# Forming two of the four Strassen-Winograd weight sums with accumulating GpSimd DMAs, with new slot rotation, load order and semaphores

A Trainium2 kernel in raw Bass, reviewed for correctness before it was run.

## The reference

~~~python
import math
import jax, jax.numpy as jnp
from jax import lax
import numpy as np
D_MODEL = 2048
BATCH = 1
SEQ = 512
DEPTH = 1
CHUNK = 64
D_MIX = D_MODEL
SB_HEADS = 8
SB_HEAD_DIM = 128
D_SB = SB_HEADS * SB_HEAD_DIM
POOL_WINDOWS = (2, 4, 8, 16)
POOL_GROUPS = len(POOL_WINDOWS)
D_POOL = D_MIX - D_SB
POOL_GROUP = D_POOL // POOL_GROUPS
D_IN = 4 * D_SB + 2 * D_POOL
Q_BLOCK = 128
EPS = 1e-6
kernel_name = "hybrid_stickbreak_pool_block"
def _rmsnorm(x, gain):
    x32 = x.astype(jnp.float32)
    y = x32 * lax.rsqrt(jnp.mean(x32 * x32, axis=-1, keepdims=True) + EPS)
    return (y * gain.astype(jnp.float32)).astype(x.dtype)
def _stick_breaking(q, k, v):
    b, h, s, dh = q.shape
    nb = s // Q_BLOCK
    scale = 1.0 / math.sqrt(dh)
    k_pos = jnp.arange(s, dtype=jnp.int32)
    q_blocks = q.reshape(b, h, nb, Q_BLOCK, dh).transpose(2, 0, 1, 3, 4)
    starts = jnp.arange(nb, dtype=jnp.int32) * Q_BLOCK
    def block(args):
        q_blk, start = args
        q_pos = start + jnp.arange(Q_BLOCK, dtype=jnp.int32)
        z = jnp.einsum('bhqd,bhkd->bhqk', q_blk, k,
                       preferred_element_type=jnp.float32) * scale
        mask = k_pos[None, :] < q_pos[:, None]
        log_keep = jnp.where(mask, jax.nn.log_sigmoid(-z), 0.0)
        log_after = lax.cumsum(log_keep, axis=3, reverse=True) - log_keep
        a = jnp.where(mask, jnp.exp(jax.nn.log_sigmoid(z) + log_after), 0.0)
        return jnp.einsum('bhqk,bhkd->bhqd', a.astype(v.dtype), v)
    out = lax.map(block, (q_blocks, starts))
    return out.transpose(1, 2, 0, 3, 4).reshape(b, h, s, dh)
def _multiscale_pool(u, w_pool, pool_scale):
    b, s, _ = u.shape
    u32 = u.astype(jnp.float32)
    c = jnp.cumsum(u32, axis=1)
    t = jnp.arange(s, dtype=jnp.int32)
    outs = []
    for g, w in enumerate(POOL_WINDOWS):
        sl = slice(g * POOL_GROUP, (g + 1) * POOL_GROUP)
        cg = c[:, :, sl]
        lag = jnp.pad(cg[:, :s - w], ((0, 0), (w, 0), (0, 0)))
        count = jnp.minimum(t + 1, w).astype(jnp.float32)[None, :, None]
        mixed = (cg - lag) / count - u32[:, :, sl]
        outs.append(jnp.einsum('bsc,cd->bsd', mixed, w_pool[g].astype(jnp.float32)))
    y = jnp.concatenate(outs, axis=-1) * pool_scale.astype(jnp.float32)
    return y.astype(u.dtype)
def setup_inputs(seed: int = 0) -> dict:
    key = jax.random.key(seed)
    ks = jax.random.split(key, 8)
    x = jax.random.normal(ks[0], (BATCH, SEQ, D_MODEL), jnp.float32)
    pre_norm_gain = 1.0 + 0.05 * jax.random.normal(ks[1], (DEPTH, D_MODEL), jnp.float32)
    w_in = jax.random.normal(ks[2], (DEPTH, D_MODEL, D_IN), jnp.float32) * D_MODEL ** -0.5
    w_pool = jax.random.normal(ks[3], (DEPTH, POOL_GROUPS, POOL_GROUP, POOL_GROUP), jnp.float32) * POOL_GROUP ** -0.5
    pool_scale = 1.0 + 0.1 * jax.random.normal(ks[4], (DEPTH, D_POOL), jnp.float32)
    w_out = jax.random.normal(ks[5], (DEPTH, D_MIX, D_MODEL), jnp.float32) * D_MIX ** -0.5
    post_norm_gain = 1.0 + 0.05 * jax.random.normal(ks[6], (DEPTH, D_MODEL), jnp.float32)
    return {"x": x, "pre_norm_gain": pre_norm_gain, "w_in": w_in, "w_pool": w_pool,
            "pool_scale": pool_scale, "w_out": w_out, "post_norm_gain": post_norm_gain}
def reference(x, pre_norm_gain, w_in, w_pool, pool_scale, w_out, post_norm_gain):
    b, s, _ = x.shape
    split_at = [D_SB, 2 * D_SB, 3 * D_SB, 4 * D_SB, 4 * D_SB + D_POOL]
    h = x
    for layer in range(DEPTH):
        hn = _rmsnorm(h, pre_norm_gain[layer])
        proj = jnp.einsum('bsd,de->bse', hn, w_in[layer])
        q, k, v, g_a, u_b, g_b = jnp.split(proj, split_at, axis=-1)
        def heads(t):
            return t.reshape(b, s, SB_HEADS, SB_HEAD_DIM).transpose(0, 2, 1, 3)
        y_a = _stick_breaking(heads(q), heads(k), heads(v))
        y_a = y_a.transpose(0, 2, 1, 3).reshape(b, s, D_SB) * jax.nn.silu(g_a)
        y_b = _multiscale_pool(u_b, w_pool[layer], pool_scale[layer]) * jax.nn.silu(g_b)
        mix = jnp.concatenate([y_a, y_b], axis=-1)
        out = jnp.einsum('bse,ed->bsd', mix, w_out[layer])
        h = h + _rmsnorm(out, post_norm_gain[layer])
    return h
_drawn_inputs = setup_inputs
def setup_inputs(seed=0):
    import zlib
    import numpy as np
    out = dict(_drawn_inputs(seed))
    spreads = {}
    factors = {}
    for name, (base, spread) in spreads.items():
        noise = np.random.default_rng([zlib.crc32(name.encode()), seed]).standard_normal(out[name].shape)
        drawn = base * np.exp(spread * noise) if base else spread * noise
        out[name] = __import__('jax').numpy.asarray(drawn.astype(out[name].dtype))
    for name, factor in factors.items():
        out[name] = (out[name] * factor).astype(out[name].dtype)
    return out
~~~

## The kernel before

This version passed the check below.

Parts that the change does not touch are left out, as marked.

~~~python
from contextlib import ExitStack
import concourse.bass as bass
from concourse import mybir
F32 = mybir.dt.float32
F32R = mybir.dt.float32r
ACT = mybir.ActivationFunctionType
ALU = mybir.AluOpType
AX_X = mybir.AxisListType.X
P = 128
BANK = 512
SEQ = 512
D = 2048
KT = D // P
HEADS = 8
HD = 128
D_SB = HEADS * HD
GROUPS = 4
WINDOWS = (2, 4, 8, 16)
MAX_WINDOW = WINDOWS[-1]
TT = SEQ // P
CHUNK = 2048
KC = CHUNK // BANK
KK = KT // KC
PER_HEAD = 5
HEAD_CHUNKS = PER_HEAD * HEADS
OUT_CHUNKS = (D // BANK) * KK
SCALE = float(HD) ** -0.5
EPS = 1e-6
WIDTH = [SEQ - P * b for b in range(TT)]
START = [0, BANK, 2 * BANK, BANK + WIDTH[1]]
TRI_COLS = sum(WIDTH)
PRODUCTS = 7
A11, R1, S2, S4, S3, A12, A22 = range(PRODUCTS)
HALF = SEQ // 2
KH = KT // 2
OPERAND = KH * HALF
QUARTER = KH * P
UNITS = HEAD_CHUNKS // 2
UNIT_KINDS = PER_HEAD
LAST_UNIT = UNITS - 1
V_STEPS = KT
V_ORDER = [k + half for k in range(KH) for half in (0, KH)]
STEPS = V_STEPS + PRODUCTS * UNITS
RAW_SLOTS = 7
HI_SLOTS = 3
X_SLOTS = 4
ROLE = [[2, 6, 0, 4, 3, 5, 1]]
for _u in range(1, UNITS):
    _r = ROLE[-1]
    ROLE.append([_r[0], _r[4], _r[5], _r[2], _r[1], _r[3], _r[6]])
OUT_KK = (0, 2, 3, 1)
MIX_ORDER = (0, 1, 2, 3, 8, 9, 10, 11, 12, 13, 4, 5, 6, 14, 15, 7)
OUT_HALVES = 2 * OUT_CHUNKS
ROW_HALVES = 2 * TT
OUT_SLOTS = 4
def step_of(u, p):
    return V_STEPS + PRODUCTS * u + p
def half_slot(j):
    return ROLE[LAST_UNIT][j % RAW_SLOTS]
def slot_turns():
    landed = [0] * RAW_SLOTS
    turn = {}
    def lands(key, slot):
        landed[slot] += 1
        turn[key] = 16 * landed[slot]
    for i in range(1, V_STEPS):
        lands(("v", i), i % RAW_SLOTS)
    for u in range(UNITS):
        for p in (0, 4, 3, 5):
            lands((u, p), ROLE[u][p])
    for j in range(OUT_HALVES + ROW_HALVES):
        lands(("half", j), half_slot(j))
    return turn
TURN = slot_turns()
def hybrid_layer(nc, xT, x, pre_gain, w_v, w_heads, w_pool, pool_scale, w_out, post_gain, out):
    with ExitStack() as ctx:
        def sb(name, shape, dt=F32, scope=ctx):
            return scope.enter_context(nc.sbuf_tensor(name, shape, dt))
        def sem(name):
            return ctx.enter_context(nc.semaphore(name))
        rstd_dram = nc.dram_tensor("rstd_dram", (SEQ,), F32, kind="Internal").ap()
        with ExitStack() as early:
            fill = sb("fill", [P, P], scope=early)
        a_hi = sb("a_hi", [P, PRODUCTS * OPERAND], F32R)
        with ExitStack() as early:
            sb("x_rows_pad", [P, 3 * OPERAND], scope=early)
            x_rows = sb("x_rows", [P, TT * D], scope=early)
        a_lo = sb("a_lo", [P, PRODUCTS * OPERAND], F32R)
        mix = sb("mix", [P, KT * SEQ])
        with ExitStack() as heads:
            raw = sb("raw", [P, RAW_SLOTS * QUARTER], scope=heads)
        with ExitStack() as heads:
            raw_lo = sb("raw_lo", [P, RAW_SLOTS * QUARTER], F32R, heads)
            post_gain_rows = sb("post_gain_rows", [P, D], scope=heads)
        sb("raw_kept", [P, RAW_SLOTS * QUARTER])
        w_hi = sb("w_hi", [P, HI_SLOTS * QUARTER], F32R)
        neg_tri = sb("neg_tri", [P, P], F32R)
        neg_ones = sb("neg_ones", [P, P], F32R)
# ... lines 99 to 151 left out
        ps = ctx.enter_context(nc.psum_tensor("ps", [P, 8 * BANK], F32))
# ... lines 153 to 155 left out
        Y = 3
        ACC = 4
        POOL = 6
        V_BANK = ((ACC, ACC + 1, 2, 0), (1, Y, POOL, POOL + 1))
# ... lines 160 to 162 left out
        def rows_bank(dc, s):
            return bank((ACC if dc % 2 == 0 else 0) + s)
        gain_loaded = sem("gain_loaded")
        scale_loaded = sem("scale_loaded")
        rows_gain_loaded = sem("rows_gain_loaded")
        x_loaded = [sem(f"x_loaded{i}") for i in range(V_STEPS)]
        w0_loaded = [sem(f"w0_loaded{i}") for i in range(2)]
        raw_loaded = [sem(f"raw_loaded{i}") for i in range(RAW_SLOTS)]
        x_rows_loaded = [sem(f"x_rows_loaded{i}") for i in range(TT)]
        wp_loaded = sem("wp_loaded")
        out_stored = sem("out_stored")
        x_hi_done = sem("x_hi_done")
        x_split = sem("x_split")
        w0_hi_done = sem("w0_hi_done")
        w0_split = sem("w0_split")
        w_hi_done = sem("w_hi_done")
        w_split = sem("w_split")
        w_summed = sem("w_summed")
        step_done = sem("step_done")
        v_rows_done = sem("v_rows_done")
        v_drained = sem("v_drained")
        squared = sem("squared")
        ms_ready = sem("ms_ready")
        rstd_ready = sem("rstd_ready")
        rstd_sent = sem("rstd_sent")
        rstd_spread = sem("rstd_spread")
        rstd_col_loaded = sem("rstd_col_loaded")
        hn_done = sem("hn_done")
        a_summed = sem("a_summed")
        a_hi_done = sem("a_hi_done")
        a_split = sem("a_split")
        pool_const = sem("pool_const")
        vec_const = sem("vec_const")
        copied = sem("copied")
        combined = sem("combined")
        qk_hi_done = sem("qk_hi_done")
        qk_ready = sem("qk_ready")
# ... lines 200 to 202 left out
        z_ln = sem("z_ln")
        softplus_done = sem("softplus_done")
        softplus_masked = sem("softplus_masked")
        softplus_hi = sem("softplus_hi")
        softplus_ready = sem("softplus_ready")
# ... lines 208 to 211 left out
        logits_done = sem("logits_done")
        weights_exp = sem("weights_exp")
        weights_masked = sem("weights_masked")
        weights_hi = sem("weights_hi")
        weights_ready = sem("weights_ready")
# ... lines 217 to 244 left out
        POOL_CONSTS = 4
        FINAL_PIECES = 2
# ... lines 247 to 249 left out
        def mix_tile(k):
            return mix[:, k * SEQ:(k + 1) * SEQ]
        def raw_slot(t, slot):
            return t[:, slot * QUARTER:(slot + 1) * QUARTER]
        def hi_slot(g):
            return w_hi[:, g % HI_SLOTS * QUARTER:(g % HI_SLOTS + 1) * QUARTER]
        def step_slot(g):
            if g < V_STEPS:
                return g % RAW_SLOTS
            return ROLE[(g - V_STEPS) // PRODUCTS][(g - V_STEPS) % PRODUCTS]
        def out_weights(t, t3, slot):
            if slot == OUT_SLOTS - 1:
                return t3[:, :]
            return t[:, (4 + slot) * OPERAND:(5 + slot) * OPERAND]
        def unit_chunks(u):
            i, r = u // UNIT_KINDS, u % UNIT_KINDS
            h0, h1 = 2 * i, 2 * i + 1
# ... lines 267 to 272 left out
        def unit_tiles(u):
# ... lines 274 to 278 left out
            if r == 1:
                return mix_tile(HEADS + h0), mix_tile(HEADS + h1)
            return mix_tile(h), mix_tile(HEADS + h)
        def p0_copy(u):
            return work[:, 0:HALF] if u % UNIT_KINDS == 0 else unit_tiles(u)[0][:, 0:HALF]
        block = ctx.enter_context(nc.Block())
        @block.sync
        def _(sp):
# ... lines 287 to 296 left out
            def load_v(i):
                if i >= RAW_SLOTS:
                    sp.wait_ge(step_done, i - RAW_SLOTS + 1)
                slot = i % RAW_SLOTS
                sp.dma_start(raw_slot(raw, slot).rearrange("p (g c) -> p g c", g=2),
                             v_weights(i)).then_inc(raw_loaded[slot], 16)
            load_x(0)
            for g in range(2):
                sp.dma_start(raw[:, g * BANK:(g + 1) * BANK],
                             w_v[g * KK][:, 0:BANK]).then_inc(w0_loaded[g], 16)
            for i in (1, 2, 3):
                load_x(i)
                load_v(i)
                load_x_rows(i - 1)
            load_x_rows(3)
            for i in (4, 5, 6):
                load_x(i)
                load_v(i)
            sp.dma_start(pool_scale_col[:, :], pool_scale).then_inc(scale_loaded, 16)
            for i in range(7, V_STEPS):
                load_x(i)
                load_v(i)
            def load_b(u, p):
                n1, n2 = unit_chunks(u)
                n = n1 if p in (0, 5) else n2
                a = QUARTER if p in (3, 5) else 0
                slot = ROLE[u][p]
                sp.dma_start(raw_slot(raw, slot),
                             w_heads[n][:, a:a + QUARTER]).then_inc(raw_loaded[slot], 16)
            def load_wp(z):
                sp.dma_start(wp_raw[:, :], w_pool[z]).then_inc(wp_loaded, 16)
            for p, last in ((0, 9), (4, 10), (3, 11), (5, 12)):
                sp.wait_ge(step_done, last + 1)
                load_b(0, p)
            for u in range(LAST_UNIT):
                i, r = u // UNIT_KINDS, u % UNIT_KINDS
                if r == 3:
                    sp.wait_ge(y_done, 2 * i + 1)
                    load_wp(2 * i)
                for p, freed in ((0, 0), (4, 1), (3, 2), (5, 3)):
                    sp.wait_ge(step_done, step_of(u, freed) + 1)
                    if r == 3 and p == 5:
                        sp.wait_ge(pool_done, 2 * i + 1)
                        load_wp(2 * i + 1)
                    load_b(u + 1, p)
            def load_half(j):
                slot = half_slot(j)
                if j < OUT_HALVES:
                    src = w_out[KK * (j // 2 // KK) + OUT_KK[j // 2 % KK]]
                    b = j % 2
                else:
                    src, b = x[(j - OUT_HALVES) // 2], j % 2
                sp.dma_start(raw_slot(raw, slot),
                             src[:, b * QUARTER:(b + 1) * QUARTER]).then_inc(raw_loaded[slot], 16)
            for j in range(RAW_SLOTS):
                sp.wait_ge(step_done, step_of(LAST_UNIT, j) + 1)
                load_half(j)
            sp.dma_start(post_gain_rows[:, :],
                         post_gain.partition_broadcast(P)).then_inc(rows_gain_loaded, 16)
            for j in range(RAW_SLOTS, OUT_HALVES + RAW_SLOTS):
# ... lines 357 to 367 left out
        @block.scalar
        def _(act):
            act.dma_start(pre_gain_col[:, :], pre_gain).then_inc(gain_loaded, 16)
            act.preload_act_table_set("natural_log_exp_and_others")
            def x_hi_of(i):
                k = V_ORDER[i]
                act.wait_ge(x_loaded[i], 16)
                if i >= X_SLOTS:
                    act.wait_ge(step_done, i - X_SLOTS + 1)
                act.activation(x_hi[i % X_SLOTS][:, :], mix_tile(k), ACT.Copy,
                               scale=pre_gain_col[:, k:k + 1]).then_inc(x_hi_done, 1)
            def w_hi_of(g):
                u, p = (g - V_STEPS) // PRODUCTS, (g - V_STEPS) % PRODUCTS
                slot = step_slot(g)
                if g < V_STEPS:
                    act.wait_ge(raw_loaded[slot], TURN["v", g])
                elif p in (0, 3, 5):
                    act.wait_ge(raw_loaded[slot], TURN[u, p])
                else:
                    act.wait_ge(w_summed, 4 * u + (1, 2, 6, 4).index(p) + 1)
                if g >= HI_SLOTS:
                    act.wait_ge(step_done, g - HI_SLOTS + 1)
                act.activation(hi_slot(g), raw_slot(raw, slot), ACT.Copy).then_inc(w_hi_done, 1)
            def square_of(s):
                rows = x_rows[:, s * D:(s + 1) * D]
                act.wait_ge(x_rows_loaded[s], 16)
                act.activation(rows, rows, ACT.Square, accum_out=ss_col[:, s:s + 1]).then_inc(squared, 1)
            def pairs(t, q, half, tok):
                k = half * KH + 2 * q
                return t[:, k * SEQ:(k + 2) * SEQ].rearrange(
                    "p (k t) -> p k t", k=2)[:, :, tok * HALF:(tok + 1) * HALF]
            def operand(t, op, q):
                a = op * OPERAND + 2 * q * HALF
                return t[:, a:a + 2 * HALF]
            def split3(t):
                return t.rearrange("p (k t) -> p k t", k=2)
            def a_hi_of(q, op):
                dst = operand(a_hi, op, q)
                if op in (A11, A12, A22):
# ... lines 407 to 409 left out
                    return
                act.wait_ge(a_summed, 4 * q + (R1, S2, S3, S4).index(op) + 1)
                if op == S3:
                    act.activation(split3(dst), pairs(mix, q, 0, 1), ACT.Copy).then_inc(a_hi_done, 1)
# ... lines 414 to 416 left out
            def v_drain(g, s):
                if (s, g) == (TT - 1, 1):
                    act.wait_ge(step_done, V_STEPS)
                else:
                    act.wait_ge(v_rows_done, 2 * s + g + 1)
# ... lines 422 to 428 left out
            act.wait_ge(w0_loaded[0], 16)
            act.activation(w_hi[:, 0:BANK], raw[:, 0:BANK], ACT.Copy).then_inc(w0_hi_done, 1)
            act.wait_ge(w0_loaded[1], 16)
            act.activation(w_hi[:, BANK:2 * BANK], raw[:, BANK:2 * BANK], ACT.Copy).then_inc(w_hi_done, 1)
            for i in (1, 2, 3):
                x_hi_of(i)
# ... lines 435 to 468 left out
            def copy_out(u, p):
                act.wait_ge(step_done, step_of(u, p) + 1)
                src = product_bank(step_of(u, p))
                if p == 0:
                    if u % UNIT_KINDS in (2, 4):
                        act.wait_ge(v_ready, u // UNIT_KINDS * 2 + u % UNIT_KINDS // 2)
                    act.activation(p0_copy(u), src, ACT.Copy).then_inc(copied, 1)
                elif p == 1:
# ... lines 477 to 498 left out
            def softplus_hi_of(h):
                act.wait_ge(softplus_masked, 2 * h + 2)
                if h % 2 == 1:
                    act.wait_ge(pool_done, h + 1)
                act.activation(tri_hi[:, :], tri[:, :], ACT.Copy).then_inc(softplus_hi, 1)
            def weights_exp_of(h):
                act.wait_ge(logits_done, h + 1)
                act.activation(tri[:, :], scores, ACT.Exp).then_inc(weights_exp, 1)
            def weights_hi_of(h):
                act.wait_ge(weights_masked, 2 * h + 2)
                act.activation(tri_hi[:, :], tri[:, :], ACT.Copy).then_inc(weights_hi, 1)
            def v_hi_of(h):
# ... lines 511 to 539 left out
            def mix_hi_of(k):
                act.wait_ge(step_done, step_of(LAST_UNIT, k // 4) + 1)
                if k < HEADS:
                    act.wait_ge(y_free, k + 1)
                else:
                    act.wait_ge(pool_free, k - HEADS + 1)
                act.activation(a_hi[:, k * SEQ:(k + 1) * SEQ], mix_tile(k), ACT.Copy).then_inc(mix_hi_done, 1)
            def o_hi_of(n):
                if n < OUT_SLOTS - 1:
                    act.wait_ge(step_done, step_of(LAST_UNIT, 4 + n) + 1)
                elif n == OUT_SLOTS - 1:
                    act.wait_ge(y_done, HEADS)
                else:
                    act.wait_ge(o_chunk_done, n - OUT_SLOTS + 1)
                for b in range(2):
                    j = 2 * n + b
                    act.wait_ge(raw_loaded[half_slot(j)], TURN["half", j])
                    act.activation(out_weights(a_hi, o_hi3, n % OUT_SLOTS)[:, b * QUARTER:(b + 1) * QUARTER],
                                   raw_slot(raw, half_slot(j)), ACT.Copy).then_inc(o_hi_done, 1)
            for u in range(UNITS):
                i, r = u // UNIT_KINDS, u % UNIT_KINDS
# ... lines 561 to 658 left out
            def rows_square(s, dc):
                n = TT * dc + s
                if dc == 3:
                    act.wait_ge(rows_done, 3 * 3 + s + 1)
                elif s == TT - 1:
                    act.wait_ge(o_chunk_done, KK * (dc + 1))
                else:
# ... lines 666 to 670 left out
            for n in range(2, OUT_CHUNKS - KK):
                if n + 2 < OUT_CHUNKS - 1 and n > 1:
                    if n + 2 >= OUT_SLOTS:
                        o_hi_of(n + 2)
# ... lines 675 to 681 left out
                rows_square(s, TT - 1)
        @block.vector
        def _(dve):
            dve.memset(neg_half[:, :], -0.5).then_inc(vec_const, 1)
            dve.memset(ones_col[:, :], 1.0).then_inc(vec_const, 1)
            VEC = 2
            def x_lo_of(i):
                k = V_ORDER[i]
                dve.wait_ge(x_hi_done, i + 1)
                dve.scalar_tensor_tensor(x_lo[i % X_SLOTS][:, :], mix_tile(k), pre_gain_col[:, k:k + 1],
                                         x_hi[i % X_SLOTS][:, :].bitcast(F32),
                                         ALU.mult, ALU.subtract).then_inc(x_split, 1)
            def w_lo_of(g):
                dve.wait_ge(w_hi_done, g + 1)
                slot = step_slot(g)
                dve.tensor_tensor(raw_slot(raw_lo, slot), raw_slot(raw, slot), hi_slot(g).bitcast(F32),
                                  ALU.subtract).then_inc(w_split, 1)
            def w_sum(u, p):
                def landed(at):
                    dve.wait_ge(raw_loaded[ROLE[u][at]], TURN[u, at])
                if p == 1:
                    dve.wait_ge(step_done, step_of(u - 1, 4) + 1 if u else 14)
                    landed(0)
                    landed(4)
                    a, b, count = 0, 4, 1
                elif p == 2:
                    dve.wait_ge(step_done, step_of(u - 1, 5) + 1 if u else 15)
                    landed(3)
                    dve.wait_ge(w_summed, 4 * u + 1)
                    a, b = 1, 3
                elif p == 6:
                    dve.wait_ge(step_done, step_of(u - 1, 6) + 1 if u else 16)
                    landed(5)
                    dve.wait_ge(w_summed, 4 * u + 2)
                    a, b = 2, 5
                else:
                    a, b = 4, 3
                dve.tensor_tensor(raw_slot(raw, ROLE[u][p]), raw_slot(raw, ROLE[u][a]),
                                  raw_slot(raw, ROLE[u][b]), ALU.add).then_inc(w_summed, 1)
            def pairs(t, q, half, tok):
                k = half * KH + 2 * q
                return t[:, k * SEQ:(k + 2) * SEQ].rearrange(
                    "p (k t) -> p k t", k=2)[:, :, tok * HALF:(tok + 1) * HALF]
            def operand(t, op, q):
                a = op * OPERAND + 2 * q * HALF
                return t[:, a:a + 2 * HALF]
            def split3(t):
                return t.rearrange("p (k t) -> p k t", k=2)
            def hn_of(q):
                if q == 0:
                    dve.wait_ge(rstd_spread, 16)
                for k in (2 * q, 2 * q + 1, KH + 2 * q, KH + 2 * q + 1):
                    dve.scalar_tensor_tensor(mix_tile(k), mix_tile(k), pre_gain_col[:, k:k + 1],
                                             rstd_rows[:, :], ALU.mult, ALU.mult).then_inc(hn_done, 1)
                dve.wait_ge(hn_done, 4 * (q + 1))
# ... lines 737 to 765 left out
            dve.wait_ge(w0_hi_done, 1)
            dve.tensor_tensor(raw_lo[:, 0:BANK], raw[:, 0:BANK], w_hi[:, 0:BANK].bitcast(F32),
                              ALU.subtract).then_inc(w0_split, 1)
            dve.wait_ge(w_hi_done, 1)
            dve.tensor_tensor(raw_lo[:, BANK:2 * BANK], raw[:, BANK:2 * BANK],
                              w_hi[:, BANK:2 * BANK].bitcast(F32), ALU.subtract).then_inc(w_split, 1)
            for i in (1, 2, 3):
                x_lo_of(i)
                w_lo_of(i)
                if i == 2:
                    dve.wait_ge(pool_const, 1)
                    dve.reciprocal(positions[:, :], positions[:, :]).then_inc(vec_const, 1)
                    dve.wait_ge(vec_const, VEC + 1)
                    for g, w in enumerate(WINDOWS):
                        dve.tensor_scalar(count_fix[:, g * MAX_WINDOW:(g + 1) * MAX_WINDOW],
                                          positions[:, :], float(w), 1.0, ALU.mult,
                                          ALU.max).then_inc(vec_const, 1)
            dve.wait_ge(squared, TT)
            dve.tensor_scalar(ms_col[:, :], ss_col[:, :], 1.0 / D, EPS, ALU.mult,
                              ALU.add).then_inc(ms_ready, 1)
            x_lo_of(4)
            w_lo_of(4)
            for i in range(2, V_STEPS):
                if i + 3 < V_STEPS:
                    x_lo_of(i + 3)
                if i >= V_STEPS - 2:
                    w_sum(0, i - V_STEPS + 3)
                if i > 2:
                    w_lo_of(i + 2)
                q, part = (i - 4) // 3, (i - 4) % 3
                if i >= 4:
                    if part == 0:
                        hn_of(q)
                        a_lo_of(q, A11)
                    if part == 1:
                        a_sums(q)
                        a_lo_of(q, R1)
                        a_lo_of(q, S2)
                    if part == 2:
                        a_sum4(q)
                        a_lo_of(q, S4)
                        if i < V_STEPS - 1:
                            for op in (S3, A12, A22):
                                a_lo_of(q, op)
            def combine(u, p):
                n1, n2 = unit_tiles(u)
                dve.wait_ge(step_done, step_of(u, p) + 1)
                src = product_bank(step_of(u, p))
                if p == 3:
                    dve.wait_ge(copied, 4 * u + 3)
                    if u % UNIT_KINDS == 0 and u:
                        dve.wait_ge(y_done, u // UNIT_KINDS * 2)
                    if u % UNIT_KINDS in (2, 4):
                        dve.wait_ge(u_mixed, u // UNIT_KINDS * 2 + u % UNIT_KINDS // 2)
                    dve.tensor_tensor(n2[:, 0:HALF], p2_neg[:, :], src, ALU.subtract).then_inc(combined, 1)
                elif p == 4:
                    dve.tensor_tensor(n2[:, HALF:SEQ], p1_neg[:, :], src,
                                      ALU.subtract).then_inc(combined, 1)
                else:
                    dve.tensor_tensor(n1[:, 0:HALF], p0_copy(u), src, ALU.add).then_inc(combined, 1)
            def k_lo_of(h):
                dve.wait_ge(qk_hi_done, 2 * h + 1)
# ... lines 828 to 833 left out
            def softplus_of(h):
                dve.wait_ge(z_ln, h + 1)
                dve.scalar_tensor_tensor(tri[:, :], scores, 0.0, tri[:, :],
                                         ALU.max, ALU.add).then_inc(softplus_done, 1)
            def softplus_lo_of(h):
                dve.wait_ge(softplus_hi, h + 1)
# ... lines 840 to 862 left out
            def u_window_of(z):
# ... lines 864 to 871 left out
                dve.tensor_tensor_scan(cumsum[:, MAX_WINDOW:], ones_col[:, 0:1].to_broadcast([P, SEQ]),
                                       src, 0.0, ALU.mult, ALU.add).then_inc(u_summed, 1)
                lagged = MAX_WINDOW - WINDOWS[z // 2]
                dve.wait_ge(u_summed, z + 1)
                dve.tensor_tensor(work[:, :], cumsum[:, MAX_WINDOW:], cumsum[:, lagged:lagged + SEQ],
                                  ALU.subtract).then_inc(u_window, 1)
            def u_mixed_of(z):
# ... lines 879 to 883 left out
                dve.wait_ge(u_fixed, z + 1)
                dve.scalar_tensor_tensor(work[:, :], work[:, :], 1.0 / WINDOWS[i], mix_tile(HEADS + z),
                                         ALU.mult, ALU.subtract).then_inc(u_mixed, 1)
            def mixed_lo_of(z):
# ... lines 888 to 894 left out
            def pool_of(i, t):
                rows = mix_tile(HEADS + 2 * i + t)
                if i == 0 and t == 0:
                    dve.wait_ge(scale_loaded, 16)
                dve.wait_ge(pool_done, 2 * i + 2)
# ... lines 900 to 902 left out
            def mix_lo_of(k):
                dve.wait_ge(mix_hi_done, MIX_ORDER.index(k) + 1)
                dve.tensor_tensor(a_lo[:, k * SEQ:(k + 1) * SEQ], mix_tile(k),
                                  a_hi[:, k * SEQ:(k + 1) * SEQ].bitcast(F32),
                                  ALU.subtract).then_inc(mix_split, 1)
            def o_lo_of(n):
                for b in range(2):
                    j = 2 * n + b
                    cols = slice(b * QUARTER, (b + 1) * QUARTER)
                    dve.wait_ge(o_hi_done, j + 1)
                    dve.tensor_tensor(out_weights(a_lo, o_lo3, n % OUT_SLOTS)[:, cols],
                                      raw_slot(raw, half_slot(j)),
                                      out_weights(a_hi, o_hi3, n % OUT_SLOTS)[:, cols].bitcast(F32),
                                      ALU.subtract).then_inc(o_split, 1)
            for u in range(UNITS):
                i, r = u // UNIT_KINDS, u % UNIT_KINDS
                h0, h1 = 2 * i, 2 * i + 1
                last = u == LAST_UNIT
                for p in range(PRODUCTS):
                    if p in (4, 5, 6):
                        combine(u, p - 1)
                    if p == 0:
                        w_sum(u, 6)
                    if p == 1:
                        w_sum(u, 4)
                    if p in (5, 6) and not last:
                        w_sum(u + 1, p - 4)
                    if u == 0 and p < 3:
                        a_lo_of(3, (S3, A12, A22)[p])
                    if u == 0 and p == 1:
                        dve.memset(cumsum[:, 0:MAX_WINDOW], 0.0).then_inc(vec_const, 1)
                    if r == 0:
                        if i > 0:
                            if p == 0:
                                gate_logsig_of(h0 - 1, 0)
                            if p == 2:
                                gate_of(h0 - 1, 0)
                            if p == 3:
                                weights_lo_of(h0 - 1)
                            if p == 4:
                                gate_logsig_of(h0 - 1, 1)
                                pool_of(i - 1, 0)
                    if r == 1:
                        if p == 0:
                            k_lo_of(h0)
                            q_lo_of(h0)
                        if p == 2 and i > 0:
                            gate_of(h0 - 1, 1)
                            y_of(h0 - 1)
# ... lines 952 to 1038 left out
            for s in range(TT):
                dve.tensor_reduce(out_ms[:, s:s + 1], out_ss[:, 4 * s:4 * s + 3], AX_X,
                                  ALU.add).then_inc(out_summed, 1)
                dve.wait_ge(out_summed, 2 * s + 1)
                dve.tensor_scalar(out_ms[:, s:s + 1], out_ms[:, s:s + 1], D * EPS, None,
                                  ALU.add).then_inc(out_summed, 1)
                dve.wait_ge(out_summed, 2 * s + 2)
                dve.wait_ge(rows_squared, 12 + s + 1)
                dve.tensor_scalar(out_ms[:, s:s + 1], out_ss[:, 4 * s + 3:4 * s + 4],
                                  out_ms[:, s:s + 1], 1.0 / D, ALU.add,
                                  ALU.mult).then_inc(out_ms_ready, 1)
                rows_gain(s, 3)
                dve.wait_ge(rows_free, TT * 3 + s + 1)
                dve.wait_ge(out_rstd_ready, s + 1)
                for a, b in final_pieces(s):
                    j = OUT_HALVES + 2 * s + a // QUARTER
                    dve.wait_ge(raw_loaded[half_slot(j)], TURN["half", j])
                    rows = mix[:, s * D + a:s * D + b]
                    c = half_slot(j) * QUARTER + a % QUARTER
                    dve.scalar_tensor_tensor(rows, rows, out_rstd[:, s:s + 1], raw[:, c:c + b - a],
                                             ALU.mult, ALU.add).then_inc(final_done, 1)
        @block.gpsimd
        def _(pool):
            pool.iota(positions[:, :], [[1, MAX_WINDOW]], base=1, channel_multiplier=0,
                      allow_small_or_imprecise_dtypes=True).then_inc(pool_const, 1)
            pool.memset(fill[:, :], -1.0).then_inc(pool_const, 1)
            pool.wait_ge(pool_const, 2)
            pool.tensor_copy(neg_ones[:, :], fill[:, :]).then_inc(pool_const, 1)
            pool.affine_select(out=neg_tri[:, :], in_=fill[:, :], compare_op=ALU.is_ge, fill=0.0, base=0,
                               pattern=[[-1, P]], channel_multiplier=1).then_inc(pool_const, 1)
            pool.wait_ge(ms_ready, 1)
            pool.wait_ge(vec_const, 1)
            pool.tensor_tensor(rstd_by_four[:, :], ms_col[:, :], neg_half[:, 0:1].to_broadcast([P, TT]),
                               ALU.pow).then_inc(rstd_ready, 1)
            def mask(done):
                for first, step in ((START[0], START[1] - START[0]), (START[3], START[2] - START[3])):
                    sq = tri[:, first:first + 2 * step].rearrange("p (b c) -> p b c", b=2)[:, :, 0:P]
                    pool.affine_select(out=sq, in_=sq, compare_op=ALU.is_gt, fill=0.0, base=0,
                                       pattern=[[0, 2], [1, P]], channel_multiplier=-1).then_inc(done, 1)
            for h in range(HEADS):
                pool.wait_ge(softplus_done, h + 1)
                mask(softplus_masked)
                pool.wait_ge(weights_exp, h + 1)
                mask(weights_masked)
            for s in range(TT):
                pool.wait_ge(out_ms_ready, s + 1)
                pool.tensor_tensor(out_rstd[:, s:s + 1], out_ms[:, s:s + 1], neg_half[:, 0:1],
                                   ALU.pow).then_inc(out_rstd_ready, 1)
        @block.tensor
        def _(pe):
            def three(dst, sta, mov, first, last):
                pe.matmul(dst, sta[0], mov[0], start=first, stop=False, skip_group_check=True)
                pe.matmul(dst, sta[0], mov[1], start=False, stop=False, skip_group_check=True)
                return pe.matmul(dst, sta[1], mov[0], start=False, stop=last, skip_group_check=True)
            def both(pair, a, b):
                return pair[0][:, a:b], pair[1][:, a:b]
            def values_step(i):
                slot = i % RAW_SLOTS
                hi, lo = hi_slot(i), raw_slot(raw_lo, slot)
                xh, xl = x_hi[i % X_SLOTS], x_lo[i % X_SLOTS]
                if i == 0:
                    for g in range(2):
                        pe.wait_ge(*((w0_hi_done, 1) if g == 0 else (w_hi_done, 1)))
                        pe.wait_ge(x_hi_done, 1)
                        for s in range(TT):
# ... lines 1104 to 1107 left out
                    for g in range(2):
                        pe.wait_ge(*((w0_split, 1) if g == 0 else (w_split, 1)))
                        for s in range(TT):
# ... lines 1111 to 1113 left out
                            mm = pe.matmul(bank(V_BANK[g][s]), xl[:, s * P:(s + 1) * P], hi[:, cols],
                                           start=False, stop=False, skip_group_check=True)
                    mm.then_inc(step_done, 1)
                    return
                pe.wait_ge(x_split, i + 1)
                pe.wait_ge(w_split, i + 1)
                for s in range(TT):
                    for g in range(2):
                        mm = three(bank(V_BANK[g][s]), both((xh, xl), s * P, (s + 1) * P),
                                   both((hi, lo), g * BANK, (g + 1) * BANK), False, i == V_STEPS - 1)
                        if i == V_STEPS - 1 and (s, g) != (TT - 1, 1):
                            mm.then_inc(v_rows_done, 1)
                mm.then_inc(step_done, 1)
            for i in range(V_STEPS):
                values_step(i)
            def product(u, p):
# ... lines 1130 to 1145 left out
                for k in range(KH):
                    a = p * OPERAND + k * HALF
                    mm = three(dst, both((hi, lo), k * P, (k + 1) * P), both((a_hi, a_lo), a, a + HALF),
                               k == 0 and p in (0, 1, 5), k == KH - 1)
                mm.then_inc(step_done, 1)
            def tri_part(b, skip=0):
                return START[b] + skip * P, START[b] + WIDTH[b]
# ... lines 1153 to 1232 left out
            mix_needed(0)
            pe.wait_ge(combined, 3 * UNITS)
            rows_tile(0, 0, 0)
            suffix_sums(HEADS - 1)
            pe.wait_ge(copied, 4 * UNITS)
            rows_tile(0, 1, 0)
            pe.wait_ge(o_split, 4)
# ... lines 1240 to 1248 left out
            for n in range(2, OUT_CHUNKS - KK):
# ... lines 1250 to 1253 left out
                for s in range(TT):
                    if c == 0 and dc == 1 and s == Y:
                        pe.wait_ge(y_free, HEADS)
                    if c == 0 and dc == 2:
                        pe.wait_ge(rows_free, s + 1)
# ... lines 1259 to 1269 left out
def kernel(x, pre_norm_gain, w_in, w_pool, pool_scale, w_out, post_norm_gain):
# ... lines 1271 to 1295 left out
    args = {name: nc.dram_tensor(name, a.shape, F32, kind="ExternalInput").ap()
            for name, a in arrays.items()}
    out = nc.dram_tensor("out", (TT, P, D), F32, kind="ExternalOutput").ap()
# ... lines 1299 to 1302 left out
~~~

## The change

The change takes two of the four weight sums of each unit off the Vector engine. Operand 1 is loaded as a plain copy of the first chunk, and operand 4 as a plain copy of the second chunk. The GpSimd queue then adds the missing quarter onto each with `accum_op=ALU.add`, counted by `t1_summed` and `t3_summed`. The slot rotation in `ROLE`, the load order on the sync queue, the `w_summed` counts and the Pool program are rearranged to fit five loads, two accumulates and two Vector sums per unit.

~~~diff
--- before.py
+++ after.py
@@ -43,12 +43,12 @@
 STEPS = V_STEPS + PRODUCTS * UNITS
 RAW_SLOTS = 7
 HI_SLOTS = 3
 X_SLOTS = 4
-ROLE = [[2, 6, 0, 4, 3, 5, 1]]
+ROLE = [[3, 2, 0, 5, 4, 6, 1]]
 for _u in range(1, UNITS):
     _r = ROLE[-1]
-    ROLE.append([_r[0], _r[4], _r[5], _r[2], _r[1], _r[3], _r[6]])
+    ROLE.append([_r[1], _r[0], _r[5], _r[3], _r[2], _r[4], _r[6]])
 OUT_KK = (0, 2, 3, 1)
 MIX_ORDER = (0, 1, 2, 3, 8, 9, 10, 11, 12, 13, 4, 5, 6, 14, 15, 7)
 OUT_HALVES = 2 * OUT_CHUNKS
 ROW_HALVES = 2 * TT
@@ -65,9 +65,9 @@
         turn[key] = 16 * landed[slot]
     for i in range(1, V_STEPS):
         lands(("v", i), i % RAW_SLOTS)
     for u in range(UNITS):
-        for p in (0, 4, 3, 5):
+        for p in (1, 0, 4, 3, 5):
             lands((u, p), ROLE[u][p])
     for j in range(OUT_HALVES + ROW_HALVES):
         lands(("half", j), half_slot(j))
     return turn
@@ -177,8 +177,10 @@
         w0_split = sem("w0_split")
         w_hi_done = sem("w_hi_done")
         w_split = sem("w_split")
         w_summed = sem("w_summed")
+        t1_summed = sem("t1_summed")
+        t3_summed = sem("t3_summed")
         step_done = sem("step_done")
         v_rows_done = sem("v_rows_done")
         v_drained = sem("v_drained")
         squared = sem("squared")
@@ -317,26 +319,26 @@
                 load_x(i)
                 load_v(i)
             def load_b(u, p):
                 n1, n2 = unit_chunks(u)
-                n = n1 if p in (0, 5) else n2
+                n = n1 if p in (0, 1, 5) else n2
                 a = QUARTER if p in (3, 5) else 0
                 slot = ROLE[u][p]
                 sp.dma_start(raw_slot(raw, slot),
                              w_heads[n][:, a:a + QUARTER]).then_inc(raw_loaded[slot], 16)
             def load_wp(z):
                 sp.dma_start(wp_raw[:, :], w_pool[z]).then_inc(wp_loaded, 16)
-            for p, last in ((0, 9), (4, 10), (3, 11), (5, 12)):
+            for p, last in ((1, 9), (0, 10), (4, 11), (3, 12), (5, 13)):
                 sp.wait_ge(step_done, last + 1)
                 load_b(0, p)
             for u in range(LAST_UNIT):
                 i, r = u // UNIT_KINDS, u % UNIT_KINDS
                 if r == 3:
                     sp.wait_ge(y_done, 2 * i + 1)
                     load_wp(2 * i)
-                for p, freed in ((0, 0), (4, 1), (3, 2), (5, 3)):
+                for p, freed in ((1, 0), (0, 1), (4, 2), (3, 3), (5, 4)):
                     sp.wait_ge(step_done, step_of(u, freed) + 1)
-                    if r == 3 and p == 5:
+                    if r == 3 and p == 3:
                         sp.wait_ge(pool_done, 2 * i + 1)
                         load_wp(2 * i + 1)
                     load_b(u + 1, p)
             def load_half(j):
@@ -382,10 +384,14 @@
                 if g < V_STEPS:
                     act.wait_ge(raw_loaded[slot], TURN["v", g])
                 elif p in (0, 3, 5):
                     act.wait_ge(raw_loaded[slot], TURN[u, p])
+                elif p == 1:
+                    act.wait_ge(t1_summed, 16 * (u + 1))
+                elif p == 4:
+                    act.wait_ge(t3_summed, 16 * (u + 1))
                 else:
-                    act.wait_ge(w_summed, 4 * u + (1, 2, 6, 4).index(p) + 1)
+                    act.wait_ge(w_summed, 2 * u + (2, 6).index(p) + 1)
                 if g >= HI_SLOTS:
                     act.wait_ge(step_done, g - HI_SLOTS + 1)
                 act.activation(hi_slot(g), raw_slot(raw, slot), ACT.Copy).then_inc(w_hi_done, 1)
             def square_of(s):
@@ -696,27 +702,18 @@
                 slot = step_slot(g)
                 dve.tensor_tensor(raw_slot(raw_lo, slot), raw_slot(raw, slot), hi_slot(g).bitcast(F32),
                                   ALU.subtract).then_inc(w_split, 1)
             def w_sum(u, p):
-                def landed(at):
-                    dve.wait_ge(raw_loaded[ROLE[u][at]], TURN[u, at])
-                if p == 1:
-                    dve.wait_ge(step_done, step_of(u - 1, 4) + 1 if u else 14)
-                    landed(0)
-                    landed(4)
-                    a, b, count = 0, 4, 1
-                elif p == 2:
+                if p == 2:
                     dve.wait_ge(step_done, step_of(u - 1, 5) + 1 if u else 15)
-                    landed(3)
-                    dve.wait_ge(w_summed, 4 * u + 1)
+                    dve.wait_ge(raw_loaded[ROLE[u][3]], TURN[u, 3])
+                    dve.wait_ge(t1_summed, 16 * (u + 1))
                     a, b = 1, 3
-                elif p == 6:
+                else:
                     dve.wait_ge(step_done, step_of(u - 1, 6) + 1 if u else 16)
-                    landed(5)
-                    dve.wait_ge(w_summed, 4 * u + 2)
+                    dve.wait_ge(raw_loaded[ROLE[u][5]], TURN[u, 5])
+                    dve.wait_ge(w_summed, 2 * u + 1)
                     a, b = 2, 5
-                else:
-                    a, b = 4, 3
                 dve.tensor_tensor(raw_slot(raw, ROLE[u][p]), raw_slot(raw, ROLE[u][a]),
                                   raw_slot(raw, ROLE[u][b]), ALU.add).then_inc(w_summed, 1)
             def pairs(t, q, half, tok):
                 k = half * KH + 2 * q
@@ -787,10 +784,10 @@
             w_lo_of(4)
             for i in range(2, V_STEPS):
                 if i + 3 < V_STEPS:
                     x_lo_of(i + 3)
-                if i >= V_STEPS - 2:
-                    w_sum(0, i - V_STEPS + 3)
+                if i == V_STEPS - 1:
+                    w_sum(0, 2)
                 if i > 2:
                     w_lo_of(i + 2)
                 q, part = (i - 4) // 3, (i - 4) % 3
                 if i >= 4:
@@ -922,12 +919,10 @@
                     if p in (4, 5, 6):
                         combine(u, p - 1)
                     if p == 0:
                         w_sum(u, 6)
-                    if p == 1:
-                        w_sum(u, 4)
-                    if p in (5, 6) and not last:
-                        w_sum(u + 1, p - 4)
+                    if p == 6 and not last:
+                        w_sum(u + 1, 2)
                     if u == 0 and p < 3:
                         a_lo_of(3, (S3, A12, A22)[p])
                     if u == 0 and p == 1:
                         dve.memset(cumsum[:, 0:MAX_WINDOW], 0.0).then_inc(vec_const, 1)
@@ -1074,13 +1069,34 @@
                 for first, step in ((START[0], START[1] - START[0]), (START[3], START[2] - START[3])):
                     sq = tri[:, first:first + 2 * step].rearrange("p (b c) -> p b c", b=2)[:, :, 0:P]
                     pool.affine_select(out=sq, in_=sq, compare_op=ALU.is_gt, fill=0.0, base=0,
                                        pattern=[[0, 2], [1, P]], channel_multiplier=-1).then_inc(done, 1)
-            for h in range(HEADS):
-                pool.wait_ge(softplus_done, h + 1)
-                mask(softplus_masked)
-                pool.wait_ge(weights_exp, h + 1)
-                mask(weights_masked)
+            def add_b(u, p, done):
+                slot = ROLE[u][p]
+                a = 0 if p == 1 else QUARTER
+                pool.wait_ge(raw_loaded[slot], TURN[u, p])
+                if u:
+                    pool.wait_ge(w_hi_done, step_of(u - 1, p) + 1)
+                pool.dma_start(raw_slot(raw, slot), w_heads[unit_chunks(u)[1]][:, a:a + QUARTER],
+                               accum_op=ALU.add).then_inc(done, 16)
+            add_b(0, 1, t1_summed)
+            add_b(0, 4, t3_summed)
+            for u in range(UNITS):
+                i, r = u // UNIT_KINDS, u % UNIT_KINDS
+                h0 = 2 * i
+                if r in (0, 2) and u:
+                    h = h0 - 1 if r == 0 else h0
+                    pool.wait_ge(weights_exp, h + 1)
+                    mask(weights_masked)
+                if u < LAST_UNIT:
+                    add_b(u + 1, 1, t1_summed)
+                if r in (1, 4):
+                    pool.wait_ge(softplus_done, h0 + 1 if r == 1 else h0 + 2)
+                    mask(softplus_masked)
+                if u < LAST_UNIT:
+                    add_b(u + 1, 4, t3_summed)
+            pool.wait_ge(weights_exp, HEADS)
+            mask(weights_masked)
             for s in range(TT):
                 pool.wait_ge(out_ms_ready, s + 1)
                 pool.tensor_tensor(out_rstd[:, s:s + 1], out_ms[:, s:s + 1], neg_half[:, 0:1],
                                    ALU.pow).then_inc(out_rstd_ready, 1)
~~~

## The check

The check is the build for the chip, then a run in the instruction-level simulator with its race detector on. The run must end, and the outputs must be finite and agree with the reference within bounds. The ways it can end:

A. it passes
B. a data race: two accesses to the same memory (SBUF, PSUM or DRAM) that nothing orders, a PSUM bank conflict among them
C. a semaphore race: a wait that different increments can meet, or an increment or clear that is not ordered with a wait and can change what the wait sees
D. deadlock or hang: instructions wait on each other for ever, whether the build finds the cycle, the simulator stops, or the run times out
E. NaN or inf turns up in an output or on the way
F. wrong values: finite, but they differ from the reference by more than the check allows
G. a read of memory that was never written or still holds another tile's data, or an access out of bounds
H. the build refuses the kernel: no space, an operand or instruction that the hardware rules do not allow, or a check of the builder such as low-precision accumulation
I. the chip stops the program with an error

## The review, before the run

**Values.** The old code formed T1 as slot 0 plus slot 4, which is `n1[:, :Q] + n2[:, :Q]`. The new code loads `n1` at offset 0 for p=1, and `add_b(u, 1)` adds `n2` at offset 0. The old T3 was slot 4 plus slot 3. The new code loads `n2` at 0 and adds `n2` at `QUARTER`. Both match, in fp32 with no cast. The remaining sums, 2 = 1+3 and 6 = 2+5, are unchanged.

**First slots.** V steps 9 to 13 leave slots 2, 3, 4, 5, 6. The list `(1, 9), (0, 10), (4, 11), (3, 12), (5, 13)` maps through `[3, 2, 0, 5, 4, 6, 1]` to exactly those slots. Roles 2 and 6 take slots 0 and 1, last used by V steps 14 and 15. `w_sum` waits `step_done` 15 and 16 for them.

**Rotation.** The next unit's roles 1, 0, 4, 3, 5 take the old roles 0, 1, 2, 3, 4. The `freed` values are 0, 1, 2, 3, 4, so they match. Role 2 takes old role 5 and role 6 keeps its own slot, both behind the matching `step_done`. The recurrence is a permutation, and `TURN` counts one landing per loaded role. `half_slot` follows `ROLE`, and the first seven half loads wait for their own steps.

**In-place low parts.** `raw_lo` takes the address `raw` released, so `w_lo_of` destroys a slot's raw data.
- In the V phase `w_sum(0, 2)` at i=15 precedes `w_lo_of(17)`, the low part of operand 1.
- In the unit loop `w_sum(u + 1, 2)` stands at the head of p=6, and `w_sum(u, 6)` at the head of p=0. With the same look-ahead of two, each precedes the low part that overwrites its source.

**Accumulate ordering.** `add_b` waits `raw_loaded[slot]` at `TURN[u, p]`, so the plain load has landed. ACT waits `16 * (u + 1)` on the sum semaphore, and DVE's low part waits `w_hi_done` behind that. `w_sum(u, 2)` waits `t1_summed` itself.

**Semaphore counts.** Vector sums run (0,2), (0,6), (1,2), so `2 * u + (2, 6).index(p) + 1` is right. The DMA for unit u waits `w_hi_done >= step_of(u - 1, p) + 1`. ACT had to see the previous 16 first, so two DMAs on one counter never overlap. DVE's wait on `t1_summed` may trail the next DMA, since `step_of(u, 0)` does not need `w_sum(u, 2)`. The value was already reached, so the wait stays unambiguous.

**Pool order.** The head sequence is softplus h0 at r=1, weights h0 at r=2, softplus h1 at r=4, weights h1 at the next r=0, and the last weights after the loop. That is the old order, eight masks of each kind. In r=1 and r=4, `add_b(u + 1, 1)` comes before the softplus wait, and needs only step (u, 0) and the high part of (u, 1). In r=0 and r=2 the weights wait comes first. `weights_lo_of(h0 - 1)` at r=0, p=3 shows the exp is early enough there; r=2 is not visible.

**Removed waits.** The Vector sum at p=5 waited for step 4, and `combine(u, 4)` still does. At i=14, `w_lo_of(16)` still implies `step_done` 14 through ACT.

**Least trusted place.** In r=3 the wait `pool_done, 2 * i + 1` now stands before the p=3 load, formerly before p=5. `w_sum(u + 1, 2)` at p=6 of the same unit needs that load. If the pool product for z=2i needed Vector work after that point, the queues would lock. The wait keeps its old place after step 3, and the second pool product must precede `softplus_hi_of` of the odd head, so the first should finish earlier in r=3.

**Build.** The Trainium skill's DMA page allows accumulation only from GpSimd, which is used here. The shown code had no GpSimd DMA before, so its scratch space in a tight SBUF is the other unseen point.

A 0.68, B 0.06, C 0.07, D 0.09, E 0.01, F 0.03, G 0.01, H 0.04, I 0.01

Forecast: A

## The result

The version passed the check. It also gave the right result on a Trainium2 chip.

## An earlier try

An earlier version of this change failed with a semaphore race:

~~~text
SemaphoreRace: Pool (I-3021) increments semaphore 142:t3_summed from 16 to 32 and is not ordered after Activation (I-617)'s wait for it >= 16, which can be met by Pool (I-3017) (incremented it to 16) and also by this update: on hardware the wait may pass after either.
~~~

From that version to this one:

~~~diff
--- before.py
+++ after.py
@@ -1068,18 +1068,20 @@
             def mask(done):
                 for first, step in ((START[0], START[1] - START[0]), (START[3], START[2] - START[3])):
                     sq = tri[:, first:first + 2 * step].rearrange("p (b c) -> p b c", b=2)[:, :, 0:P]
                     pool.affine_select(out=sq, in_=sq, compare_op=ALU.is_gt, fill=0.0, base=0,
                                        pattern=[[0, 2], [1, P]], channel_multiplier=-1).then_inc(done, 1)
             def add_b(u, p, done):
                 slot = ROLE[u][p]
                 a = 0 if p == 1 else QUARTER
                 pool.wait_ge(raw_loaded[slot], TURN[u, p])
+                if u:
+                    pool.wait_ge(w_hi_done, step_of(u - 1, p) + 1)
                 pool.dma_start(raw_slot(raw, slot), w_heads[unit_chunks(u)[1]][:, a:a + QUARTER],
                                accum_op=ALU.add).then_inc(done, 16)
             add_b(0, 1, t1_summed)
             add_b(0, 4, t3_summed)
             for u in range(UNITS):
                 i, r = u // UNIT_KINDS, u % UNIT_KINDS
                 h0 = 2 * i
                 if r in (0, 2) and u:
                     h = h0 - 1 if r == 0 else h0
~~~

## Which parts matter

Each of these was run through the same check:

- the change without its part at lines 336 to 387 (from `for p, freed in ((0, 0), (4, 1), (3, 2), (5, 3)):`) of the kernel before: failed with a data race ("RaceCondition: Single-core race (core 0) / WRITE(raw) without proper synchronization with prior op READ(raw_lo) which is PE instruction #411, but this WRITE is only synchronized with PE instructions through #408. The current op is SDMA packets on HWDGE queue of SP (qSPDynamicHW) engines 0,1,2,3,4,5,6,7,8,9,10,11,12,13,14,15 (#43 on engine 0). / Prior Instruction I-3605 :  PE Matmult out=[dt.float32@ps_set+2560:[[4096, 128], [1, 256]]] in=[dt.float32r@a_hi_set+2048:[[14336, 128], [1, 256]], dt.float32r@raw_lo_set+2048:[[7168, 128], [1, 128]]] start_tensor")
- the change without its part at lines 700 to 792 (from `def landed(at):`) of the kernel before: failed with a data race ("RaceCondition: Single-core race (core 0) / READ(raw) without proper synchronization with prior op WRITE(raw) that updates t3_summed to 16, but this READ only waited on t3_summed >= 0. The prior op is SDMA packets on SWDGE queue 0 (qPoolDynamic) engines 0,1,2,3,4,5,6,7,8,9,10,11,12,13,14,15 (#1 on engine 0). / Prior Instruction I-3021 :  PL DMACopy wait:S[raw_loaded4]>=48 out=[dt.float32@raw_set+4096:[[7168, 128], [1, 1024]]] in=[dt.float32@w_heads_set+263168:[[2048, 128], [1, 1024]]] queue=qPoolDynamic mode=Copy oob_is_err=True cce_op=AluOpType.add singl")
- the change without its part at lines 926 to 1082 (from `if p == 1:`) of the kernel before: deadlocked ("DeadlockException: Deadlock detected! / simulate(): machine quiescent with 54 timeline(s) still parked — deadlock: /   core 0 I-110: parked on SemWait { wait: SyncWait { sync_type: semaphore, id: 143, ant_name: Some("step_done"), wait_mode: sem_ge_imm, wait_value: Some(17), wait_reg: None }, receive_overhead_ns: 0 }")

## Why

**The two summing semaphores decide it.** Each `add_b` adds 16 to `t1_summed` or `t3_summed`, once per unit, and ACT waits `16 * (u + 1)`. The try without `pool.wait_ge(w_hi_done, step_of(u - 1, p) + 1)` failed: Pool raised `t3_summed` "from 16 to 32" with nothing placing that after ACT's wait for 16.

Numbers show why the other waits did not help. The plain load of (1, 4) waits for step (0, 2). ACT's high part of (0, 4) may run any time after step (0, 1), by `act.wait_ge(step_done, g - HI_SLOTS + 1)`. Neither comes first by necessity.

The added line closes this. `w_hi_done` counts one per step, so `step_of(u - 1, p) + 1` is reached only by ACT's high part of (u - 1, p), which had already waited for `16 * u`. The Trainium skill's DMA page gives the hazard: one DMA's sixteen engine increments arrive separately, and with two DMAs in flight on one semaphore the later one's can fill the earlier one's count.

**The slot rotation and the load list must agree.** New roles 1, 0, 4, 3, 5 take old roles 0, 1, 2, 3, 4, and the list is `((1, 0), (0, 1), (4, 2), (3, 3), (5, 4))`. The run without the part at lines 336 to 387 keeps the old pair `(0, 0)` (and ACT's old waits on `w_summed`), so role 0 of the next unit would land in old role 1's slot after step (u, 0) only.

The race message fits. `raw_lo_set+2048` is slot 2, which is `ROLE[0][1]`, and `a_hi_set+2048` is operand 1 at k = 0. With 24 matmuls for each V step (those of trip 0 are partly left out), PE #408 ends step (0, 0) and #411 is the third matmul of step (0, 1), its first with the low part.

**The Vector sums must not read a slot being accumulated.** The run without the part at lines 700 to 792 failed on a read of `raw` that "only waited on t3_summed >= 0". The old sum for p=1 reads roles 0 and 4 and waits only for `step_done` and `raw_loaded`. The DMA in that message writes offset 4096, slot 4, which is `ROLE[0][4]`. In the passing version DVE sums read only roles 1, 3, 2 and 5, and `dve.wait_ge(t1_summed, 16 * (u + 1))` covers role 1.

**The accumulate follows its plain load.** `pool.wait_ge(raw_loaded[slot], TURN[u, p])` orders them. The printed wait, `raw_loaded4]>=48`, checks by hand: V steps 4 and 11 land in slot 4, and (0, 4) is third. The source offset 263168 is 262144 + 1024, the second chunk at `QUARTER`, as the algebra needs. Dropping that wait was not run.

**The Pool program must issue the adds.** With the part at lines 926 to 1082 left out there is no `add_b`. In code order, `w_sum(0, 2)` in the last V trip and ACT's high part of step (0, 1) then wait for a `t1_summed` that nobody raises. The run deadlocked with `step_done` short of 17. The message names only `step_done`, and the chain from `t1_summed` to it passes through lines left out, so it is an inference.

**Not settled.** DVE also waits on `t1_summed`, and no printed line puts the next unit's DMA after that wait. Lines left out may order it, or the detector may accept it because ACT had already seen the value. The early message named only `t3_summed`; whether `t1_summed` would have been reported too is unknown. Moving the second `load_wp` from before p=5 to before p=3 was not run by itself.

## On a chip

The version gave the right result on a Trainium2 chip, which shows values and not speed. That other timings stay safe rests on the code's waits: those for full multiples of 16 on the DMA semaphores, and those on `w_hi_done` and `step_done` that order one DMA after earlier work. That a GpSimd DMA can be held up while the Vector engine runs a 2-port mode rests on the Trainium skill's SBUF page, and its cost here was not shown.

## The review in hindsight

The forecast was right. The deciding step was: "ACT had to see the previous 16 first, so two DMAs on one counter never overlap." The sentence before it in the review names the very line whose absence made the earlier try fail. The rotation check, freed steps 0 to 4 against old roles 0 to 4, is the one the run with the old load list bears out, and the run that kept the old sums shows that a Vector read of an accumulated slot needs a wait of the kind checked in `w_sum(u, 2)` or to be ordered behind something that waited, though its message named `t3_summed` and not `t1_summed`.

One step is sound for the data, since the next DMA is issued only after ACT saw the full count, but no run tests it by itself: "The value was already reached, so the wait stays unambiguous." It argues from the counter's value, while the earlier try's message asks for the increment to be ordered after the wait. The pass shows that the place holds, not that this reason is the one.

The review put its least trust in the `pool_done` wait on the sync queue. Neither that place nor any other failed in the version reviewed. The earlier try failed at the summing semaphores, which the review had checked and found in order.

## What to carry to other kernels

When a DMA stream reuses one semaphore trip after trip and each trip's count is waited for, check that each new DMA is ordered after a wait for the previous full count, not merely after its own buffer is free. An accumulating DMA also has to wait for the load that it adds to. When work moves from a compute engine to a DMA, find every old reader of the target and check that it waits on the new semaphore or is ordered behind something that did, and that slot rotation and load order still agree.
